# A change to a kernel

A Trainium2 kernel in Tile. Each change is traced through the code before it is run; then its result is given, and at the end why.

## The reference

~~~python
import numpy as np
def setup_inputs():
    batch, seq, dim = 32, 1024, 2048
    return {
        "grad_output": np.random.randn(batch, seq, dim).astype(np.float32),
    }
def reference(grad_output: np.ndarray) -> np.ndarray:
    return np.sum(grad_output, axis=(0, 1)).astype(np.float32)
import numpy as _np_drawn
_drawn = setup_inputs
def setup_inputs():
    _np_drawn.random.seed(23049383)
    return _drawn()
~~~

## The kernel

This version passes the check below.

~~~python
from contextlib import ExitStack
import concourse.bass as bass
import concourse.tile as tile
from concourse import mybir
from concourse._compat import with_exitstack
P = 128
ROWS = 8
RING = 3
FOLDS = (3, 3, 3)
PAIR = 2
SINGLE = (2, 1)
PLACES = (0, 3, 8, 11, 6, 13, 14)
N = 512
HALF = 256
@with_exitstack
def kernel_body(
    ctx: ExitStack,
    tc: tile.TileContext,
    grad_output: bass.AP,
    out: bass.AP,
):
    nc = tc.nc
    fp32 = mybir.dt.float32
    D = out.shape[-1]
    flat = grad_output.rearrange("b s d -> (b s) d")
    R = flat.shape[0]
    G = P // 4
    W = ROWS * D
    tail_rows = sum(FOLDS) + PAIR + sum(SINGLE) + 1
    n_bulk = R // P // ROWS - (1 + tail_rows) // ROWS
    c1, c2 = 2 * N, 2 * N + 2 * HALF
    assert R % (P * ROWS) == 0 and tail_rows == 2 * ROWS - 1 and n_bulk % RING == 0
    assert D == c2 + 2 * HALF
    add = mybir.AluOpType.add
    def sb(name, cols):
        return nc.alloc_sbuf_tensor(name, [P, cols], fp32).ap()
    def ps(name):
        return nc.alloc_psum_tensor(name, [P, N], fp32).ap()
    ring = sb("ring", RING * W)
    sumrow = sb("sumrow", D)
    ones = sb("ones", P)
    zero = sb("zero", N)
    warm = sb("warm", 8)
    res1 = ring[:, (n_bulk - 1) % RING * W :][:, :N]
    res = ring[:, (n_bulk - 1) % RING * W + N :][:, : D - c1]
    acc1, acc2, acc3 = ps("acc1"), ps("acc2"), ps("acc3")
    ends = (c1, c2, D)
    sem = nc.alloc_semaphore
    full = [sem(f"full{s}") for s in range(RING)]
    fold_in = [sem(f"fold_in{k}") for k in range(len(FOLDS))]
    pair_in, paired = sem("pair_in"), sem("paired")
    summed, moved = sem("summed"), sem("moved")
    single_in = [sem(f"single_in{k}") for k in range(len(SINGLE))]
    part_in = [sem(f"part_in{k}") for k in range(3)]
    part_done = [sem(f"part_done{k}") for k in range(3)]
    part_res = [sem(f"part_res{k}") for k in range(3)]
    cons, folded, free, taken = sem("cons"), sem("folded"), sem("free"), sem("taken")
    stored, warm_in, first_in = sem("stored"), sem("warm_in"), sem("first_in")
    def wait(engine, semaphore, value):
        engine.wait_ge(semaphore, value).then_inc(semaphore, -value)
    def slot(s, r0, r1):
        return ring[:, s * W + r0 * D : s * W + r1 * D]
    row = 0
    def load(dst, m, semaphore):
        nonlocal row
        src = flat[row : row + m * P]
        row += m * P
        if m > 1:
            src = src.rearrange("(p m) d -> p (m d)", p=P)
        return nc.sync.dma_start(out=dst, in_=src).then_inc(semaphore, 16)
    tc.no_tile_sem_insts.add(load(sumrow[:], 1, first_in).ins.name)
    for i in range(RING):
        tc.no_tile_sem_insts.add(load(slot(i, 0, ROWS), ROWS, full[i]).ins.name)
    tc.close()
    tc.compile()
    for i in range(RING, n_bulk):
        nc.sync.wait_ge(free, i - RING + 2)
        load(slot(i % RING, 0, ROWS), ROWS, full[i % RING])
    sizes = FOLDS + (PAIR,) + SINGLE
    tail = []
    for k, semaphore in enumerate(fold_in + [pair_in] + single_in):
        s, q = divmod(PLACES[k], ROWS)
        if q == 0:
            nc.sync.wait_ge(free, n_bulk - RING + 2 + s)
        s = (n_bulk + s) % RING
        assert q + sizes[k] <= ROWS
        load(slot(s, q, q + sizes[k]), sizes[k], semaphore)
        tail.append(slot(s, q, q + sizes[k]))
    s, q = divmod(PLACES[-1], ROWS)
    last = slot((n_bulk + s) % RING, q, q + 1)
    for semaphore, c0, c in zip(part_in, (0,) + ends, ends):
        nc.sync.dma_start(out=last[:, c0:c], in_=flat[row:, c0:c]).then_inc(semaphore, 16)
    wait(nc.sync, free, 1 + n_bulk)
    nc.vector.memset(ones[:], 1.0).then_inc(warm_in, 1)
    nc.vector.memset(zero[:], 0.0).then_inc(cons, 1)
    def fold(rows, m):
        while m > 2:
            h = m // 2
            nc.vector.tensor_tensor(
                out=rows[:, : h * D], in0=rows[:, : h * D],
                in1=rows[:, (m - h) * D : m * D], op=add,
            )
            nc.vector.drain()
            m -= h
        wait(nc.vector, taken, 1)
        nc.vector.tensor_tensor(
            out=sumrow[:], in0=rows[:, :D], in1=rows[:, D : 2 * D], op=add
        ).then_inc(folded, 1)
    wait(nc.vector, first_in, 16)
    nc.vector.sem_inc(folded, 1)
    with nc.vector.Fori(0, n_bulk // RING):
        for s in range(RING):
            wait(nc.vector, full[s], 16)
            fold(slot(s, 0, ROWS), ROWS)
    for k, rows in enumerate(tail[: len(FOLDS)]):
        wait(nc.vector, fold_in[k], 16)
        fold(rows, FOLDS[k])
    pair = tail[len(FOLDS)]
    wait(nc.vector, pair_in, 16)
    nc.vector.tensor_tensor(
        out=pair[:, :D], in0=pair[:, :D], in1=pair[:, D:], op=add
    ).then_inc(paired, 1)
    wait(nc.vector, taken, 1)
    wait(nc.vector, summed, 1)
    nc.vector.tensor_copy(
        out=acc3[: 2 * G, :HALF], in_=acc2[: 2 * G, HALF:]
    ).then_inc(moved, 1)
    wait(nc.tensor, cons, 1)
    for sums, m in (acc1, P), (acc2, 2 * G):
        nc.tensor.matmul(
            sums[:m, :], lhsT=ones[:, :m], rhs=zero[:, :], start=True, stop=False,
            skip_group_check=True,
        )
    def matmul(sums, g, rhs, stop=False):
        return nc.tensor.matmul(
            sums[g * G : (g + 1) * G, :], lhsT=ones[:, :G], rhs=rhs, start=False,
            stop=stop, tile_position=(0, g * G), skip_group_check=True,
        )
    def sum_row(row):
        for h in range(2):
            matmul(acc1, 2 + h, row[:, h * N : (h + 1) * N])
        halves = row[:, c1:].rearrange("p (k h x) -> p h k x", k=2, x=HALF)
        for h in range(2):
            ins = matmul(acc2, h, halves[:, h, :, :])
        return ins
    def filler():
        nc.tensor.matmul(
            acc3[:, :], lhsT=ones[:], rhs=zero[:], start=True, stop=False,
            skip_group_check=True,
        )
    with nc.tensor.Fori(0, 1 + n_bulk):
        wait(nc.tensor, folded, 1)
        nc.tensor.sem_inc(free, 1)
        sum_row(sumrow).then_inc(taken, 1)
    with nc.tensor.Fori(0, len(FOLDS)):
        for _ in range(3):
            filler()
        wait(nc.tensor, folded, 1)
        sum_row(sumrow).then_inc(taken, 1)
    wait(nc.tensor, single_in[0], 16)
    for q in range(SINGLE[0]):
        sum_row(tail[-2][:, q * D : (q + 1) * D])
    wait(nc.tensor, paired, 1)
    sum_row(pair[:, :D])
    wait(nc.tensor, single_in[1], 16)
    sum_row(tail[-1]).then_inc(summed, 1)
    wait(nc.tensor, part_in[0], 16)
    for h in range(2):
        ins = matmul(acc1, 2 + h, last[:, h * N : (h + 1) * N], stop=True)
    ins.then_inc(part_done[0], 1)
    wait(nc.tensor, moved, 1)
    for k, sums in (1, acc2[:, :HALF]), (2, acc3[:, :HALF]):
        wait(nc.tensor, part_in[k], 16)
        for h in range(2):
            c0 = ends[k - 1] + h * HALF
            ins = matmul(sums, h, last[:, c0 : c0 + HALF], stop=True)
        ins.then_inc(part_done[k], 2)
    wait(nc.scalar, warm_in, 1)
    nc.scalar.copy(out=warm[:], in_=ones[:, :8])
    wait(nc.scalar, part_done[0], 1)
    nc.scalar.copy(out=res1[2 * G :, :], in_=acc1[2 * G :, :]).then_inc(part_res[0], 1)
    for k in (1, 2):
        c0 = ends[k - 1] - c1
        sums = (acc2, acc3)[k - 1]
        wait(nc.vector, part_done[k], 1)
        nc.vector.tensor_copy(
            out=res[:1, c0 : c0 + HALF], in_=sums[:1, :HALF]
        ).then_inc(part_res[k], 1)
        wait(nc.scalar, part_done[k], 1)
        nc.scalar.copy(
            out=res[:1, c0 + HALF : c0 + 2 * HALF], in_=sums[G : G + 1, :HALF]
        ).then_inc(part_res[k], 1)
    wait(nc.sync, part_res[0], 1)
    nc.sync.dma_start(
        out=out[:c1].rearrange("(g x) -> g x", x=N), in_=res1[2 * G :: G, :]
    ).then_inc(stored, 16)
    for k in (1, 2):
        c0, c = ends[k - 1], 2 * HALF
        wait(nc.sync, part_res[k], 2)
        nc.sync.dma_start(
            out=out[c0 : c0 + c].rearrange("(g x) -> g x", g=1),
            in_=res[:1, c0 - c1 : c0 - c1 + c],
        ).then_inc(stored, 16)
    wait(nc.sync, stored, 48)
_INS = ['grad_output']
_OUTS = [((2048,), 'float32')]
def kernel(**inputs):
    import numpy as _np
    import concourse.bacc as _bacc
    import concourse.tile as _tile
    from concourse import mybir as _mybir
    from concourse.bass_utils import run_bass_kernel_spmd as _run
    nc = _bacc.Bacc("TRN2", target_bir_lowering=False, num_devices=1)
    arrays, args = {}, []
    for name in _INS:
        a = _np.ascontiguousarray(inputs[name])
        if a.dtype.kind in "iu":
            a = a.astype(_np.int64)
        arrays[f"in_{name}_dram"] = a
        args.append(nc.dram_tensor(f"in_{name}_dram", a.shape, _mybir.dt.from_np(a.dtype), kind="ExternalInput").ap())
    for i, (shape, dtype) in enumerate(_OUTS):
        dt = _mybir.dt.from_np(_np.dtype(dtype))
        args.append(nc.dram_tensor(f"out_{i}_dram", shape, dt, kind="ExternalOutput").ap())
    with _tile.TileContext(nc) as tc:
        kernel_body(tc, *args)
    r = _run(nc, [arrays], core_ids=[0])
    got = tuple(r.results[0][f"out_{i}_dram"] for i in range(len(_OUTS)))
    return got[0]
~~~

## The check

Each version is built for the chip and then run in the instruction-level simulator with its race detector on. The run must end, and the outputs must be finite and agree with the reference within bounds. A version can fail by a data race, a semaphore race, a deadlock, NaN or inf, wrong values, a read of memory that it has not written, or a refusal by the build. The simulator fills memory that was never written with NaN and refuses most reads of bytes that still belong to an earlier tile. Tile gives a tile its slot at its first write; tiles of one tag take their slots in the order in which the code first writes them, while other ready work may be reordered; a deadlock over slots is found when the kernel is built.

## Change 1, to the kernel above

~~~diff
--- before.py
+++ after.py
@@ -4,14 +4,13 @@
 from concourse import mybir
 from concourse._compat import with_exitstack
 P = 128
+X = 256
 ROWS = 8
 RING = 3
-FOLDS = (3, 3, 3)
-PAIR = 2
+FOLDS = (4, 4)
+PAIR = 3
 SINGLE = (2, 1)
-PLACES = (0, 3, 8, 11, 6, 13, 14)
-N = 512
-HALF = 256
+PLACES = (0, 4, 8, 11, 13, 14)
 @with_exitstack
 def kernel_body(
     ctx: ExitStack,
@@ -28,9 +27,11 @@
     W = ROWS * D
     tail_rows = sum(FOLDS) + PAIR + sum(SINGLE) + 1
     n_bulk = R // P // ROWS - (1 + tail_rows) // ROWS
-    c1, c2 = 2 * N, 2 * N + 2 * HALF
+    N = 2 * X
+    c1 = 4 * X
+    ends = (c1, c1 + N, D)
     assert R % (P * ROWS) == 0 and tail_rows == 2 * ROWS - 1 and n_bulk % RING == 0
-    assert D == c2 + 2 * HALF
+    assert D == c1 + 2 * N
     add = mybir.AluOpType.add
     def sb(name, cols):
         return nc.alloc_sbuf_tensor(name, [P, cols], fp32).ap()
@@ -41,10 +42,9 @@
     ones = sb("ones", P)
     zero = sb("zero", N)
     warm = sb("warm", 8)
-    res1 = ring[:, (n_bulk - 1) % RING * W :][:, :N]
-    res = ring[:, (n_bulk - 1) % RING * W + N :][:, : D - c1]
-    acc1, acc2, acc3 = ps("acc1"), ps("acc2"), ps("acc3")
-    ends = (c1, c2, D)
+    res1 = ring[:, (n_bulk - 1) % RING * W :][:, :X]
+    res = ring[:, (n_bulk - 1) % RING * W + X :][:, : D - c1]
+    acc, acc2 = ps("acc"), ps("acc2")
     sem = nc.alloc_semaphore
     full = [sem(f"full{s}") for s in range(RING)]
     fold_in = [sem(f"fold_in{k}") for k in range(len(FOLDS))]
@@ -53,7 +53,7 @@
     single_in = [sem(f"single_in{k}") for k in range(len(SINGLE))]
     part_in = [sem(f"part_in{k}") for k in range(3)]
     part_done = [sem(f"part_done{k}") for k in range(3)]
-    part_res = [sem(f"part_res{k}") for k in range(3)]
+    left_res, right_res = sem("left_res"), sem("right_res")
     cons, folded, free, taken = sem("cons"), sem("folded"), sem("free"), sem("taken")
     stored, warm_in, first_in = sem("stored"), sem("warm_in"), sem("first_in")
     def wait(engine, semaphore, value):
@@ -93,7 +93,7 @@
     wait(nc.sync, free, 1 + n_bulk)
     nc.vector.memset(ones[:], 1.0).then_inc(warm_in, 1)
     nc.vector.memset(zero[:], 0.0).then_inc(cons, 1)
-    def fold(rows, m):
+    def fold(rows, m, dst=sumrow, semaphore=folded):
         while m > 2:
             h = m // 2
             nc.vector.tensor_tensor(
@@ -102,10 +102,11 @@
             )
             nc.vector.drain()
             m -= h
-        wait(nc.vector, taken, 1)
+        if dst is sumrow:
+            wait(nc.vector, taken, 1)
         nc.vector.tensor_tensor(
-            out=sumrow[:], in0=rows[:, :D], in1=rows[:, D : 2 * D], op=add
-        ).then_inc(folded, 1)
+            out=dst[:, :D], in0=rows[:, :D], in1=rows[:, D : 2 * D], op=add
+        ).then_inc(semaphore, 1)
     wait(nc.vector, first_in, 16)
     nc.vector.sem_inc(folded, 1)
     with nc.vector.Fori(0, n_bulk // RING):
@@ -117,18 +118,12 @@
         fold(rows, FOLDS[k])
     pair = tail[len(FOLDS)]
     wait(nc.vector, pair_in, 16)
-    nc.vector.tensor_tensor(
-        out=pair[:, :D], in0=pair[:, :D], in1=pair[:, D:], op=add
-    ).then_inc(paired, 1)
+    fold(pair, PAIR, pair, paired)
     wait(nc.vector, taken, 1)
-    wait(nc.vector, summed, 1)
-    nc.vector.tensor_copy(
-        out=acc3[: 2 * G, :HALF], in_=acc2[: 2 * G, HALF:]
-    ).then_inc(moved, 1)
     wait(nc.tensor, cons, 1)
-    for sums, m in (acc1, P), (acc2, 2 * G):
+    def clear(sums):
         nc.tensor.matmul(
-            sums[:m, :], lhsT=ones[:, :m], rhs=zero[:, :], start=True, stop=False,
+            sums[:, :], lhsT=ones[:], rhs=zero[:], start=True, stop=False,
             skip_group_check=True,
         )
     def matmul(sums, g, rhs, stop=False):
@@ -136,25 +131,20 @@
             sums[g * G : (g + 1) * G, :], lhsT=ones[:, :G], rhs=rhs, start=False,
             stop=stop, tile_position=(0, g * G), skip_group_check=True,
         )
+    def groups(row):
+        return row.rearrange("p (k g x) -> p g k x", k=2, x=X)
     def sum_row(row):
-        for h in range(2):
-            matmul(acc1, 2 + h, row[:, h * N : (h + 1) * N])
-        halves = row[:, c1:].rearrange("p (k h x) -> p h k x", k=2, x=HALF)
-        for h in range(2):
-            ins = matmul(acc2, h, halves[:, h, :, :])
+        for g in range(4):
+            ins = matmul(acc, g, groups(row)[:, g, :, :])
         return ins
-    def filler():
-        nc.tensor.matmul(
-            acc3[:, :], lhsT=ones[:], rhs=zero[:], start=True, stop=False,
-            skip_group_check=True,
-        )
+    clear(acc)
     with nc.tensor.Fori(0, 1 + n_bulk):
         wait(nc.tensor, folded, 1)
         nc.tensor.sem_inc(free, 1)
         sum_row(sumrow).then_inc(taken, 1)
     with nc.tensor.Fori(0, len(FOLDS)):
         for _ in range(3):
-            filler()
+            clear(acc2)
         wait(nc.tensor, folded, 1)
         sum_row(sumrow).then_inc(taken, 1)
     wait(nc.tensor, single_in[0], 16)
@@ -165,43 +155,39 @@
     wait(nc.tensor, single_in[1], 16)
     sum_row(tail[-1]).then_inc(summed, 1)
     wait(nc.tensor, part_in[0], 16)
-    for h in range(2):
-        ins = matmul(acc1, 2 + h, last[:, h * N : (h + 1) * N], stop=True)
+    for g in range(4):
+        ins = matmul(acc[:, :X], g, groups(last)[:, g, 0, :], stop=True)
     ins.then_inc(part_done[0], 1)
     wait(nc.tensor, moved, 1)
-    for k, sums in (1, acc2[:, :HALF]), (2, acc3[:, :HALF]):
+    for k in (1, 2):
         wait(nc.tensor, part_in[k], 16)
-        for h in range(2):
-            c0 = ends[k - 1] + h * HALF
-            ins = matmul(sums, h, last[:, c0 : c0 + HALF], stop=True)
+        for g in (2 * k - 2, 2 * k - 1):
+            ins = matmul(acc2[:, :X], g, groups(last)[:, g, 1, :], stop=True)
         ins.then_inc(part_done[k], 2)
     wait(nc.scalar, warm_in, 1)
     nc.scalar.copy(out=warm[:], in_=ones[:, :8])
+    wait(nc.scalar, summed, 1)
+    nc.scalar.copy(out=acc2[:, :X], in_=acc[:, X:]).then_inc(moved, 1)
     wait(nc.scalar, part_done[0], 1)
-    nc.scalar.copy(out=res1[2 * G :, :], in_=acc1[2 * G :, :]).then_inc(part_res[0], 1)
+    nc.scalar.copy(out=res1[:, :], in_=acc[:, :X]).then_inc(left_res, 1)
     for k in (1, 2):
-        c0 = ends[k - 1] - c1
-        sums = (acc2, acc3)[k - 1]
-        wait(nc.vector, part_done[k], 1)
-        nc.vector.tensor_copy(
-            out=res[:1, c0 : c0 + HALF], in_=sums[:1, :HALF]
-        ).then_inc(part_res[k], 1)
-        wait(nc.scalar, part_done[k], 1)
-        nc.scalar.copy(
-            out=res[:1, c0 + HALF : c0 + 2 * HALF], in_=sums[G : G + 1, :HALF]
-        ).then_inc(part_res[k], 1)
-    wait(nc.sync, part_res[0], 1)
+        for g, engine, copy in (
+            (2 * k - 2, nc.vector, nc.vector.tensor_copy),
+            (2 * k - 1, nc.scalar, nc.scalar.copy),
+        ):
+            wait(engine, part_done[k], 1)
+            copy(
+                out=res[:1, g * X : (g + 1) * X], in_=acc2[g * G : g * G + 1, :X]
+            ).then_inc(right_res, 1)
+    wait(nc.sync, left_res, 1)
     nc.sync.dma_start(
-        out=out[:c1].rearrange("(g x) -> g x", x=N), in_=res1[2 * G :: G, :]
+        out=out[:c1].rearrange("(g x) -> g x", x=X), in_=res1[::G, :]
     ).then_inc(stored, 16)
-    for k in (1, 2):
-        c0, c = ends[k - 1], 2 * HALF
-        wait(nc.sync, part_res[k], 2)
-        nc.sync.dma_start(
-            out=out[c0 : c0 + c].rearrange("(g x) -> g x", g=1),
-            in_=res[:1, c0 - c1 : c0 - c1 + c],
-        ).then_inc(stored, 16)
-    wait(nc.sync, stored, 48)
+    wait(nc.sync, right_res, 4)
+    nc.sync.dma_start(
+        out=out[c1:].rearrange("(g x) -> g x", g=1), in_=res[:1, :]
+    ).then_inc(stored, 16)
+    wait(nc.sync, stored, 32)
 _INS = ['grad_output']
 _OUTS = [((2048,), 'float32')]
 def kernel(**inputs):
~~~

### Trace

1. The hunks in order:
   - Constants: `X = 256`, FOLDS (4, 4), PAIR 3, PLACES (0, 4, 8, 11, 13, 14).
   - Shapes: N becomes local, with `ends = (1024, 1536, 2048)`.
   - Buffers: `res1` and `res` are now X and 1024 columns in the ring. Banks `acc`, `acc2` replace three.
   - Semaphores: `left_res`, `right_res` replace `part_res`.
   - `fold` gains `dst` and `semaphore`. The pair goes through it, and the VectorE move of sums is removed.
   - PE: `clear`, a four-group `sum_row`, and fillers into `acc2`.
   - Ending: the last row's matmuls target `acc` then `acc2`, ScalarE does the move, and the copies and stores are rebuilt.

2. Counts. R = 32768, so 256 rows per partition and 32 groups. tail_rows = 8 + 3 + 3 + 1 = 15 and n_bulk = 32 - 2 = 30, divisible by 3, so both asserts hold. D = 1024 + 1024 holds too.

3. Places. The sizes are (4, 4, 3, 2, 1).
   - Ring slot 0 gets rows 0-3 and 4-7.
   - Ring slot 1 gets 0-2, 3-4, row 5, and `last` at row 6. Nothing overlaps.
   - The waits fall at q == 0: k=0 needs `free` >= 29, k=2 needs 30.
   - PE raises `free` to i+2 once fold i has signalled `folded`. Fold 27 (slot 0) gives 29 and fold 28 (slot 1) gives 30, so no load overwrites an unfinished bulk slot.
   - The final wait takes 31, matching 31 PE trips.

4. Does `fold` still add every row? With m=4: h=2, rows 0-1 += rows 2-3, a drain, then row 0 + row 1 into `sumrow`. With m=3 for the pair: row 0 += row 2, a drain, then row 0 + row 1 into `pair[:, :D]`, raising `paired`. The `drain()` separates the dependent VectorE operations. `dst is sumrow` is true for the default argument, so only the pair skips `taken`. Its destination is its own slot, which PE reads only after `paired`. Closed.

5. Semaphore balance.
   - `folded`: 1 + 30 + 2 = 33 raised; PE waits 31 + 2.
   - `taken`: 33 raised; VectorE waits 30 + 2 in folds plus the closing one, 33.
   - `summed` has one increment and one ScalarE wait.
   - `moved` has one increment, by ScalarE, and one PE wait.
   - `part_done[k]` rises by 2 for k = 1 and 2; VectorE and ScalarE each take 1.
   - `right_res` gets four increments and the single wait needs all 4, so no subset can meet it.
   - `stored` gets 32.

   No wait cycle: ScalarE's `summed` wait precedes its `part_done[0]` wait, and PE reaches both without needing ScalarE.

6. Values in `acc`. `groups(row)` views column k*1024 + g*256 + x, so rhs for g is [128, 2, 256], 512 moving columns, one bank. Quadrant g of `acc` holds out[g*256+x] in columns 0-255 and out[1024+g*256+x] in columns 256-511. `clear(acc)` has start=True over all 128 partitions and writes zeros, so every bit is set and later start=False matmuls add.

7. Values in `acc2`. Six `clear(acc2)` calls run before `summed`, leaving bits set on all quadrants. ScalarE then writes `acc2[:, :X]`. The Trainium skill's PSUM page says engine writes leave these bits alone, so the last row's start=False matmuls add onto the moved sums. Groups 0, 1 arrive with k=1 and 2, 3 with k=2; `last` columns 1024 + g*256 match `ends`. The numbers are right if the accesses are ordered.

8. Output. `res1[::G, :]` takes partitions 0, 32, 64, 96, 256 columns each, giving out[0:1024]. `res[:1, g*X:...]` takes quadrant g, giving out[1024:]. Both lie in ring slot 2, whose last user is fold 29, ordered before through `folded`, PE and `summed` or `part_done`. The copies start at partitions 0, 32, 64, 96 with fp32 operands. Closed.

9. The moved read: what runs beside `nc.scalar.copy(out=acc2[:, :X], in_=acc[:, X:])`? It starts after `summed`, raised on the last matmul of `sum_row(tail[-1])`. PE's next lines are `wait(nc.tensor, part_in[0], 16)` and four `matmul(acc[:, :X], g, ...)`. Only after those does PE meet `wait(nc.tensor, moved, 1)`. Does `part_in[0]` order them? It is raised by a load on the sync queue, which has no dependence on ScalarE. So PE may write bank `acc`, quadrants 0-3, columns 0-255, while ScalarE reads the same bank, quadrants 0-3, columns 256-511.

10. Do disjoint columns excuse it? The Trainium skill's PSUM page says no: a TensorE write and a ScalarE read on one bank and quadrant collide, even at disjoint columns. In the earlier version the matching gap held only writes to `acc1` while VectorE read `acc2`, two banks. Merging both halves into `acc` removes that separation, and `moved` sits too late to cover it.

11. The other near pair: ScalarE and VectorE read `acc2` quadrants 0, 1 after `part_done[1]` while PE writes quadrants 2, 3 for k=2. The bank is shared but the quadrants differ, which the same page allows. ScalarE's later read of `acc[:, :X]` follows `part_done[0]`, and PE touches only `acc2` after that. VectorE and ScalarE reads of `acc2` also fall in different quadrants. These close on the quadrant rule.

12. Weighing: the arithmetic, slots and counts hold. The unordered ScalarE read of `acc[:, X:]` against PE's writes to `acc[:, :X]` is the one fault found; it exists on every schedule as a missing order, although actual overlap depends on when `part_in[0]` lands. If the detector looked only at overlapping bytes, or saw no overlap in time, the version would come through with right values. The forecast is a PSUM bank conflict reported as a data race.

Verdict before the run: it fails with a data race (chance of passing: 24 in 100).

### Result

The version failed with a data race.

~~~text
PsumBankConflict: PSUM bank conflict (core 0): Activation READ(acc) and the earlier PE WRITE(acc) both use PSUM bank 0, partitions 0-31, and nothing orders them: the earlier instruction is PE instruction #156 and engine Activation is only synchronized with PE instructions through #155.
Prior Instruction I-249 :  PE Matmult out=[dt.float32@acc_set:[[512, 32], [1, 256]]] in=[dt.float32@ring_set+28672:[[49152, 128], [1, 256]], dt.float32@ones_set:[[128, 128], [1, 32]]] start_tensor_calc=False stop_tensor_calc=True tile_size=(128, 32) tile_position=(0, 0) 
Current Instruction I-263 : ACT TensorCopy out=[dt.float32@acc2_set:[[512, 128], [1, 256]]] in=[dt.float32@acc_set+256:[[512, 128], [1, 256]]]  update:S[moved]++1
~~~

## Trying a fix

Step 9 found this. Activation #I-263 is the copy reading `acc[:, X:]`; PE #156 (I-249), at tile position (0, 0), is the group-0 write to `acc[:, :X]`. Synchronization through #155 is `summed`. The missing order is `moved` before these writes.

~~~diff
--- before.py
+++ after.py
@@ -155,9 +155,9 @@
     wait(nc.tensor, single_in[1], 16)
     sum_row(tail[-1]).then_inc(summed, 1)
+    wait(nc.tensor, moved, 1)
     wait(nc.tensor, part_in[0], 16)
     for g in range(4):
         ins = matmul(acc[:, :X], g, groups(last)[:, g, 0, :], stop=True)
     ins.then_inc(part_done[0], 1)
-    wait(nc.tensor, moved, 1)
     for k in (1, 2):
         wait(nc.tensor, part_in[k], 16)
~~~

PE now passes `moved` before any last-row write, so the copy out of `acc` finishes first. `moved` needs only `summed`, already raised by PE, so no cycle arises and counts stay unchanged. The later reads of `acc2` beside PE writes use different quadrants; the message names partitions 0-31, which suggests the detector separates quadrants. A hidden fault in the rebuilt copies or stores is the remaining risk. Chance of passing: 91 in 100.

The patched version passed the check.

The run confirms that `moved` ahead of the four matmuls removes the reported conflict; the patched version was not run on a chip. The patch cures the fault and gives up the overlap of those matmuls with the copy. Waiting for `part_done[0]` before the copy would also order them. "needs only `summed`" omits ScalarE's earlier wait on `warm_in`. The message does not name #155, but `summed` is the only semaphore raised by PE that ScalarE waits on before this copy.

## Why change 1 failed

Two engines may not touch one PSUM bank and 32-partition quadrant without order, a read against a write included. The Trainium skill's PSUM page states the rule, and the message applies it. Before the change, the matmuls at this point wrote `acc1` while the move read `acc2`, a separate bank.

On a chip the harm needs overlap in time: the skill measured wrong data and error 1004 for a TensorE write against a ScalarE read. This kernel on a chip: not run.

The trace in hindsight. The forecast was right, by the true cause. Steps 9 and 10 decided it, and both hold. Recounted: 33 for `folded` and `taken`, 31 for `free`, thresholds 29 and 30, six fillers, 4 for `right_res` and 32 for `stored` all hold.

The result settles step 12's doubt: the check reported a missing order on a shared bank and partitions, with no shared bytes needed. Step 11's quadrant argument keeps its support, since the patched version retains those `acc2` reads beside PE's writes to other quadrants and passes.

To carry over. When accumulators that sat in separate PSUM banks are merged into one, recheck every pair of accesses by two engines that no semaphore orders, such as a matmul issued between the semaphore that releases a reader and the wait for that reader, by bank and quadrant and not by columns.
